# A change to a kernel

A Trainium2 kernel in raw Bass. Each change is traced through the code before it is run; then its result is given, and at the end why.

## The inputs

From the reference program:

~~~python
D_MODEL = 1024
BATCH = 1
SEQ = 256
DEPTH = 2
GRID_W = 64
CTX_LEN = 256
HEAD_DIM = 64
Q_BLOCK = 128
D_FF = 2816
N_MOD = 9
ROPE_BASE = 10000.0
EPS = 1e-6
NEG = -1e30
A_HEADS = 8
A_KV_HEADS = 2
A_WINDOW = 128
B_HEADS = 4
B_V_DIM = 2 * HEAD_DIM
C_HEADS = 8
C_Q_RANK = 768
C_KV_RANK = 256
C_NOPE = 64
C_ROPE = 32
C_V = 64
D_HEADS = 8
D_WIN_ROWS = 8
D_WIN_COLS = 16
N_EVEN = (DEPTH + 1) // 2
N_ODD = DEPTH // 2
AB_SPLITS = (A_HEADS * HEAD_DIM, B_HEADS * 2 * HEAD_DIM, A_KV_HEADS * HEAD_DIM, A_KV_HEADS * HEAD_DIM, B_HEADS * 2 * HEAD_DIM, B_HEADS * B_V_DIM)
AB_Q_WIDTH = AB_SPLITS[0] + AB_SPLITS[1]
AB_IN = sum(AB_SPLITS)
AB_OUT = A_HEADS * HEAD_DIM + B_HEADS * B_V_DIM
CD_SPLITS = (C_Q_RANK, D_HEADS * HEAD_DIM, C_KV_RANK + C_ROPE, D_HEADS * HEAD_DIM, D_HEADS * HEAD_DIM)
CD_Q_WIDTH = CD_SPLITS[0] + CD_SPLITS[1]
CD_IN = sum(CD_SPLITS)
CD_OUT = C_HEADS * C_V + D_HEADS * HEAD_DIM
NORM_EPS = 1e-6
D_FF_2 = 2752
A_HEADS_2 = 6
A_WIDTH = 384
def setup_inputs(seed=0):
    out = dict(first_inputs(seed))
    for name, value in second_inputs(seed + 1).items():
        if name != "x":
            out[name + "_2"] = value
    return out
def setup_inputs(seed=0):
    import zlib
    import numpy as np
    out = dict(_drawn_inputs(seed))
    spreads = {}
    factors = {'a_q_norm': 8.0,
     'a_k_norm': 8.0,
     'a_sink': 8.0,
     'b_q_norm': 4.565,
     'b_k_norm': 4.424,
     'b_lambda_q1': 6.615,
     'b_lambda_k1': 8.0,
     'b_lambda_q2': 5.075,
     'b_lambda_k2': 7.941,
     'c_q_a_norm': 8.0,
     'c_kv_a_norm': 5.801,
     'c_q_nope_norm': 8.0,
     'c_q_rope_norm': 8.0,
     'c_k_nope_norm': 8.0,
     'c_k_rope_norm': 8.0,
     'd_q_norm': 8.0,
     'd_k_norm': 8.0,
     'd_rpb': 3.79,
     'ffn1_norm_2': 2.958,
     'rwkv_k_k_2': 7.21,
     'rwkv_k_a_2': 4.365,
     'rwkv_ln_w_2': 5.464,
     'rwkv_ln_b_2': 8.0,
     'rwkv_vres_mu_2': 11.185,
     'rwkv_v0_2': 16.687,
     'dsa_kv_norm_2': 6.484,
     'ffn2_norm_2': 4.386,
     'final_norm_2': 7.886}
    for name, (base, spread) in spreads.items():
        noise = np.random.default_rng([zlib.crc32(name.encode()), seed]).standard_normal(out[name].shape)
        drawn = base * np.exp(spread * noise) if base else spread * noise
        out[name] = jnp.asarray(drawn.astype(out[name].dtype))
    for name, factor in factors.items():
        out[name] = (out[name] * factor).astype(out[name].dtype)
    return out
~~~

## The kernel

This version passes the check below. Parts that the changes do not touch are left out, as marked.

~~~python
from contextlib import ExitStack, contextmanager
import numpy as np
import concourse.bass as bass
from concourse import mybir
F32 = mybir.dt.float32
ALU = mybir.AluOpType
ACT = mybir.ActivationFunctionType
AX = mybir.AxisListType
P = 128
D = 1024
KD = D // P
T = 256
TC = 512
CH = 256
CHUNK = KD * CH
WEIGHT_SLOTS = 4
N_MOD = 9
# ... lines 18 to 23 stand in the diff
NEG = -1e30
TAKEN = -3e38
# ... lines 26 to 34 left out
LORA, MV = 9, 25
# ... lines 36 to 38 left out
def param_layout():
# ... lines 40 to 47 left out
    out, at = {}, 0
    for n, w in widths:
# ... lines 50 to 55 stand in the diff
SHARED2 = [("cosr", T), ("sinr", T), ("retm", 4 * 384), ("prodm", 512), ("levelm", LEVELS * 128), ("scanm", 768),
           ("causal", 2 * T)]
class Hand:
    def __init__(self, eng, plan):
        self.eng, self.plan = eng, plan
        self.wait_ge = eng.wait_ge
        self.seen, self.per = {}, {}
        self.turn, self.stages, self.per_turn = None, 0, {}
        self.job = {"A": 0, "V": 0, "chunk": 0, "split": 0}
    def next(self, sem, n=1):
        self.seen[sem] = self.seen.get(sem, 0) + n
        return self.seen[sem] if self.turn is None or not self.per.get(sem) else self.turn * self.per[sem] + self.seen[sem]
    @contextmanager
    def repeat(self, turns, jobs, per=None):
        per = per or {}
        before = dict(self.seen)
        with self.eng.Fori(0, turns) as i:
            self.turn, self.per, self.per_turn = i, per, jobs
            yield i
        for sem, n in self.seen.items():
            assert n - before.get(sem, 0) == per.get(sem, 0), (sem, n - before.get(sem, 0))
        self.turn = None
        for sem, n in per.items():
            self.seen[sem] += n * (turns - 1)
        for kind, n in jobs.items():
            self.job[kind] += n * (turns - 1)
# ... lines 82 to 95 stand in the diff
    def splits(self, chunk):
        return self._turns(chunk // WEIGHT_SLOTS + 2, "chunk")
    def uses(self, split):
        return split if self.turn is None else self.turn * self.per_turn["split"] + split
# ... lines 100 to 105 left out
def build(nc, A, stop=None):
# ... lines 107 to 109 left out
    with ctx:
        def sb(name, shape):
            return ctx.enter_context(nc.sbuf_tensor(name, shape, F32))
        def sem(name):
            return ctx.enter_context(nc.semaphore(name))
# ... lines 115 to 118 left out
        bmod = sb("bmod", [P, 2, 144])
        cT = sb("cT", [P, KD, 32])
# ... lines 121 to 128 left out
        arena = sb("arena", [P, ARENA])
# ... lines 130 to 132 left out
        h_lo = over("h_lo", arena_at, [P, KD, TC])
# ... lines 134 to 137 left out
        banks = {p: [ctx.enter_context(nc.psum_tensor(f"bank{p}{b}", [P, 512], F32)) for b in range(4)] for p in "AV"}
        full = {p: [sem(f"full_{p}{b}") for b in range(4)] for p in "AV"}
        freed = {p: [sem(f"freed_{p}{b}") for b in range(4)] for p in "AV"}
        landed = [sem(f"chunk_landed{s}") for s in range(WEIGHT_SLOTS)]
        used = [sem(f"chunk_used{s}") for s in range(WEIGHT_SLOTS)]
        s_par, s_x, s_tab, s_tab2 = sem("params_in"), sem("x_in"), sem("tables1_in"), sem("tables2_in")
        s_bias, s_biasroom, s_room = sem("biases_in"), sem("biases_room"), sem("tables2_room")
        s_out, s_vdone = sem("out_stored"), sem("out_ready")
        v_self, a_self, pe_self = sem("vector_step"), sem("scalar_step"), sem("tensor_step")
        v_pe, a_pe = sem("vector_made_operand"), sem("scalar_made_operand")
        v_a, a_v = sem("vector_made_for_scalar"), sem("scalar_made_for_vector")
# ... lines 149 to 154 stand in the diff
        def par(name, i=0, n=1, rows=slice(0, P)):
            at = PK[name][0] + i
            return pk[rows, at:at + n]
        cat = {}
# ... lines 159 to 177 left out
        squares, _ = room(0, KD, TC)
        silb, _end = room(20480, 4, TC)
        hid32, _end = room(_end, 2, TC)
        rsum, _ = room(22528, TC)
        assert _end <= 24064
        cond_rows, _ = room(0, 4, CH)
        side_mods, _ = room(24064, 4 * N_MOD * 4)
        side_rows, _ = room(24064 + 4 * N_MOD * 4, 2, CH)
        def groups(n):
            return [(0, 0)] if n == T else [(0, 0), (1, T)]
        def pe_norm(pe, n):
            pe.stage()
            j = pe.take("V")
            pe.wait_ge(freed["V"][j % 4], pe.opens(j))
            bank = banks["V"][j % 4]
            stream.let_go()
            for k in range(KD):
                if k % 2 == 0:
# ... lines 196 to 214 stand in the diff
                out = silb[:, k % 4, :] if split else hT[:, k, :]
                if affine:
                    for g, o in groups(n):
                        ins = act.eng.activation(out[:, o:o + T], out[:, o:o + T], ACT.Identity,
                                                 bias=mods[:, 8 * (affine - 1) + k, g:g + 1],
                                                 scale=mods[:, 8 * affine + k, g:g + 1])
                if split:
                    if affine:
                        ins.then_inc(a_self, 1)
                        act.wait_ge(a_self, act.next(a_self))
                    act.eng.activation(h_hi[:, k, 0:n], out[:, 0:n], ACT.Copy).then_inc(a_v, 1)
                else:
                    ins.then_inc(h_made, 1)
        def act_first(act, S, i):
            c, sp = plan[S["name"]]["chunk"] + i, plan[S["name"]]["split"] + i
            act.wait_ge(landed[c % WEIGHT_SLOTS], act.lands(c))
            act.wait_ge(split_used, act.uses(sp))
            act.eng.activation(S["hi"][:, i % 2, :], ring[:, c % WEIGHT_SLOTS, :], ACT.Copy).then_inc(hi_made, 1)
        def pool_rest(g, S, n):
            at = plan[S["name"]]
            for i in range(n):
                if i == 1:
                    g.wait_ge(h_made, at["h"])
                g.wait_ge(hi_made, at["split"] + i + 1)
# ... lines 239 to 251 left out
        def pe_split(pe, S, chunk, out, cols, tokens, rows=False, first=False):
# ... lines 253 to 266 left out
        def pe_split_tile(pe, S, chunk, c, w, n, first=False):
            j = pe.take("A")
            pe.wait_ge(freed["A"][j % 4], pe.opens(j))
            pe_split(pe, S, chunk, banks["A"][j % 4][0:w, 0:n], slice(c, c + w), slice(0, n),
                     first=first).then_inc(full["A"][j % 4], 1)
        def pe_split_rows(pe, S, chunk, c, w, n):
            for tt in range(n // P):
                j = pe.take("A")
# ... lines 275 to 288 stand in the diff
        def act_root(act, job, out, over, eps):
            act.wait_ge(full["V"][job % 4], act.fills(job))
            bank = banks["V"][job % 4]
# ... lines 292 to 300 stand in the diff
            v.wait_ge(v_self, v.next(v_self))
            for k in range(KD + 2 * bool(split)):
                if k < KD:
                    out = silb[:, k % 4, 0:n] if split else hT[:, k, 0:n]
                    if affine:
                        ins = v.eng.tensor_tensor(out, xT[:, k, 0:n], rsum[:, 0:n], ALU.mult)
                    else:
                        ins = v.eng.scalar_tensor_tensor(out, xT[:, k, 0:n], par(gain, k), rsum[:, 0:n], ALU.mult, ALU.mult)
                    if affine or split:
                        ins.then_inc(v_self, 1)
                        v.wait_ge(v_self, v.next(v_self))
                        v.eng.sem_inc(v_a, 1)
                    elif gain != "final":
                        ins.then_inc(h_made, 1)
                if split and k >= 2:
                    v.wait_ge(a_v, v.next(a_v))
                    v.eng.tensor_tensor(split["h_lo"][:, k - 2, 0:n], silb[:, (k - 2) % 4, 0:n], h_hi[:, k - 2, 0:n].bitcast(F32),
                                        ALU.subtract).then_inc(h_made, 1)
            if gain == "final":
                ins.then_inc(s_vdone, 1)
        class Stream:
            def __init__(self):
                self.pending, self.held = None, None
            def next(self, pe):
                c = pe.job["chunk"]
                pe.job["chunk"] += 1
                pe.wait_ge(landed[c % WEIGHT_SLOTS], pe.lands(c))
                self.pending, self.held = self.held, c % WEIGHT_SLOTS
                return ring[:, c % WEIGHT_SLOTS, :]
            def mm(self, pe, out, lhsT, rhs, start, stop):
                ins = pe.eng.matmul(out, lhsT, rhs, start=start, stop=stop)
                if self.pending is not None:
                    ins.then_inc(used[self.pending], 1)
                    self.pending = None
                return ins
            def let_go(self):
                self.pending, self.held = self.held, None
        stream = Stream()
        def by_k(chunk, kt=KD, w=CH):
            return chunk[:, 0:kt * w].rearrange("p (k c) -> p k c", k=kt)
        def segment(cols):
            out = []
            for c in range(0, cols, CH):
                tiles = [(q, min(P, cols - c - q)) for q in range(0, min(CH, cols - c), P)]
# ... lines 345 to 352 stand in the diff
                hi, lo = w
                a, b = rhs
                pairs = ((lo, a), (hi, b), (hi, a))
                for q, (l, r) in enumerate(pairs):
                    ins = pe.eng.matmul(out, l[wc], r, start=start and q == 0, stop=stop and q == 2)
                    if first and q == 0:
                        ins.then_inc(split_used, 1)
                return ins
            def run(cols):
# ... lines 362 to 368 stand in the diff
                    if kind == "down":
                        if jobs is None:
# ... lines 371 to 377 stand in the diff
                    pe.wait_ge(used[c % WEIGHT_SLOTS], pe.splits(c))
                    if kind == "down":
                        w = [m[:, b, :].rearrange("p (r c) -> p r c", r=2) for m in (w_hi, w_lo)]
                        for q, (_, rows) in enumerate(tiles):
                            r = slice(0, rows)
# ... lines 383 to 390 left out
                        continue
                    w = [m[:, b, :].rearrange("p (k c) -> p k c", k=KD) for m in (w_hi, w_lo)]
# ... lines 393 to 415 stand in the diff
                        for _, w in tiles:
                            j = act.take("A")
                            act.wait_ge(full["A"][j % 4], act.fills(j))
                            act.eng.activation(silb[0:w, j % 4, 0:n], banks["A"][j % 4][0:w, 0:n],
                                               ACT.Silu).then_inc(freed["A"][j % 4], 1)
                    if kind == "up":
                        for q, (_, w) in enumerate(tiles):
                            act.wait_ge(v_a, act.next(v_a))
# ... lines 424 to 451 stand in the diff
                        v.eng.tensor_tensor(hid_lo[0:w, at, 0:n], hid32[0:w, q, 0:n], hid_hi[0:w, at, 0:n].bitcast(F32),
                                            ALU.subtract).then_inc(v_self, 1)
                        v.wait_ge(v_self, v.next(v_self))
# ... lines 455 to 473 stand in the diff
            for q, (c, w, n) in enumerate(plan_):
                j = pe.take("A")
                pe.wait_ge(freed["A"][j % 4], pe.opens(j))
# ... lines 477 to 482 left out
        def pe_rows(pe, chunk, kt, c, w, n, lhs_of):
            for tt in range(n // P):
                j = pe.take("A")
                pe.wait_ge(freed["A"][j % 4], pe.opens(j))
# ... lines 487 to 490 left out
        def act_out(act, dst, rows=slice(0, P), width=None, func=ACT.Copy, bias=None, scale=1.0, skip=0):
            j = act.take("A")
            act.wait_ge(full["A"][j % 4], act.fills(j))
            bank = banks["A"][j % 4]
            src = bank[rows, skip:width]
            if len(dst.shape) == 3:
                src = src.rearrange("p (a b) -> p a b", a=dst.shape[1])
# ... lines 498 to 516 left out
                    for q in range(len(it["tiles"])):
                        ins = pe.eng.matmul(bank[:, 0:it["n"]], ones[it["size"]], sq[i % 2][:, q * it["n"]:(q + 1) * it["n"]],
                                            start=q == 0, stop=q == len(it["tiles"]) - 1)
# ... lines 520 to 522 left out
                for tile in it["tiles"]:
# ... lines 524 to 535 left out
                    rot[i - 1] = [base + q for q in range(len(items[i - 1]["tiles"]))]
                    base += len(items[i - 1]["tiles"])
            return norm, rot, base
        def act_heads(act, items, sq, rt):
            act.stage()
            norm, _, _ = heads_jobs(items, act.job["V"])
# ... lines 542 to 549 left out
                for q, tile in enumerate(items[i]["tiles"]):
# ... lines 551 to 559 left out
        def vec_heads(v, items, rt, inv_t, rot_t):
            v.stage()
            norm, rot, end = heads_jobs(items, v.job["V"])
# ... lines 563 to 570 left out
                    for q, tile in enumerate(it["tiles"]):
# ... lines 572 to 576 left out
                        elif q == len(it["tiles"]) - 1:
# ... lines 578 to 580 left out
                    for _ in it["tiles"]:
                        v.eng.sem_inc(v_pe, 1)
            def rotate(i):
                it = items[i]
                n = it["n"]
                for q, tile in enumerate(it["tiles"]):
                    v.wait_ge(full["V"][rot[i][q] % 4], v.fills(rot[i][q]))
                    bank = banks["V"][rot[i][q] % 4]
                    _, cos, sin = it["rot"]
                    v.eng.tensor_tensor(rot_t[:, 0:n], bank[:, 0:n], cat[sin][:, 0:n], ALU.mult).then_inc(freed["V"][rot[i][q] % 4], 1)
# ... lines 591 to 602 left out
        def item(tiles, n, size, over=None, gains=None, rot=None):
            return {"tiles": tiles, "n": n, "size": size, "over": over or size, "gains": gains, "rot": rot}
# ... lines 605 to 628 left out
        def pe_att(pe, gs, W, side=0):
            pe.stage()
            us = flat(gs)
            for st in att_steps(gs, side):
                u = st["front"]
                if u is not None:
                    for parts in us[u][2]["maps"]:
                        j = pe.take("V")
                        pe.wait_ge(freed["V"][j % 4], pe.opens(j))
                        bank = banks["V"][j % 4]
                        for i, (q, k) in enumerate(parts):
# ... lines 640 to 652 stand in the diff
                    j = pe.take("A")
                    pe.wait_ge(freed["A"][j % 4], pe.opens(j))
                    bank = banks["A"][j % 4]
                    pe.wait_ge(v_pe, pe.next(v_pe))
# ... lines 657 to 659 left out
                if st["group"] is not None:
                    g = st["group"]
                    pe.wait_ge(freed["A"][turned % 4], pe.frees(turned))
                    jo = pe.take("A")
                    pe.wait_ge(freed["A"][jo % 4], pe.opens(jo))
                    bank = banks["A"][jo % 4]
                    n = P * len(gs[g]["units"])
                    r = gs[g]["rows"]
                    for c, val in enumerate(gs[g]["vals"]):
                        ins = pe.eng.matmul(bank[r, 0:n], val, W["pT"][:, g % 2, c, 0:n], start=c == 0,
                                            stop=c == len(gs[g]["vals"]) - 1)
                    ins.then_inc(full["A"][jo % 4], 1)
# ... lines 672 to 684 stand in the diff
            act.stage()
            us = flat(gs)
            jobs, end = att_jobs(gs, act.job["A"], side)
            scores = act.job["V"]
            for st in att_steps(gs, side):
                u = st["front"]
                if st["rows"] is not None:
                    c, j = st["rows"], jobs["rows", st["rows"]]
                    act.job["chunk"] += 1
                    act.wait_ge(full["A"][j % 4], act.fills(j))
                    act.eng.activation(side_rows[:, c % 2, :], banks["A"][j % 4][:, 0:CH], ACT.Copy).then_inc(freed["A"][j % 4], 1)
                if u is not None:
                    un = us[u][2]
                    for m in range(len(un["maps"])):
                        act.wait_ge(v_a, act.next(v_a))
# ... lines 700 to 733 left out
        def vec_att(v, gs, W, side=0):
            v.stage()
            us = flat(gs)
            jobs, end = att_jobs(gs, v.job["A"], side)
            v.job["chunk"] += side
            for u in range(len(us) + DEEP - 1):
# ... lines 740 to 765 left out
                if done >= 0:
# ... lines 767 to 771 left out
                    st = W["st"]
# ... lines 773 to 847 left out
        bias1, _ = room(16000, 16, T)
# ... lines 849 to 902 left out
        gate, s1 = room(s1, 3, T)
# ... lines 904 to 920 left out
        U, _ = room(s3 - 2 * 12 * P, 384)
        SA, _ = room(s3 - 2 * 12 * P + 384, 384)
        S, _ = room(s3 - 2 * 12 * P + 768, 2, 192)
# ... lines 924 to 949 left out
        def pe_mod(pe):
            pe.stage()
            stream.let_go()
            pe.wait_ge(a_pe, pe.next(a_pe))
            jm = pe.take("V")
# ... lines 955 to 961 stand in the diff
                    j = pe.take("A")
                    pe.wait_ge(freed["A"][j % 4], pe.opens(j))
                    for k in range(KD):
                        g = slice(32 * (k % 4), 32 * (k % 4) + 32)
# ... lines 966 to 969 left out
                for c, j in enumerate(jobs):
                    pe.wait_ge(freed["A"][j % 4], pe.frees(j))
                    for t in range(2):
                        ins = stream.mm(pe, banks["V"][jm % 4][:, bass.ds(i * 16 + 4 * c + 2 * t, 2)],
                                        cond_rows[:, c, t * P:(t + 1) * P], cat["sel"], True, True)
                ins.then_inc(mod_turn, 1)
# ... lines 976 to 982 stand in the diff
                    act.wait_ge(full["A"][j % 4], act.fills(j))
                    act.eng.activation(cond_rows[:, c, :], banks["A"][j % 4][:, 0:CH], ACT.Copy).then_inc(freed["A"][j % 4], 1)
# ... lines 985 to 1000 stand in the diff
            pe.stage()
            for c in range(KD):
                if c % 2 == 0:
                    w = by_k(stream.next(pe))
                p = "A" if c < 4 else "V"
                j = pe.take(p)
                pe.wait_ge(freed[p][j % 4], pe.opens(j))
# ... lines 1008 to 1033 left out
        def act_mix0(act):
            act.stage()
            items = rope_items0()
            norm, _, _ = heads_jobs(items, act.job["V"])
# ... lines 1038 to 1099 left out
        def act_mix1(act):
            act.stage()
            items = items1a()
            norm, _, _ = heads_jobs(items, act.job["V"])
# ... lines 1104 to 1117 left out
            norm, _, _ = heads_jobs(items, act.job["V"])
# ... lines 1119 to 1165 left out
        def pe_mix2(pe, l):
            S2 = SPLIT2[l]
            def tiles(chunks, width=P):
# ... lines 1169 to 1363 left out
        def act_mix2(act, l):
            def tiles(first, n):
# ... lines 1366 to 1451 left out
        def vec_mix2(v, l):
            E = v.eng
            a0 = v.job["A"]
            first = a0 + 4 + LORA
# ... lines 1456 to 1485 left out
                E.tensor_scalar(w2[:, t, :], bank[:, 0:T], 1e-24, None, ALU.max).then_inc(freed["V"][j % 4], 1)
# ... lines 1487 to 1540 left out
                E.tensor_tensor(k_[:, t, :], bank[:, 0:T], v_[:, t, :], ALU.mult).then_inc(freed["V"][j % 4], 1)
# ... lines 1542 to 1557 left out
            for lev in range(LEVELS):
# ... lines 1559 to 1570 left out
                for m in ([Xh, XTh] if lev < LEVELS - 1 else [XTh]):
                    for q in range(3):
# ... lines 1573 to 1575 left out
                        dst = m[:, 2 * q:2 * q + 2, :]
                        E.tensor_tensor(dst, dst, bank[:, :].rearrange("p (a b) -> p a b", a=2), ALU.add).then_inc(freed["V"][j % 4], 1)
# ... lines 1578 to 1592 left out
                    E.tensor_copy(dst[o, :], bank[o, 0:384]).then_inc(freed["V"][j % 4], 1)
# ... lines 1594 to 1602 left out
                    E.tensor_tensor(S1, bank[:, 0:192], S[:, ci % 2, :], ALU.add).then_inc(freed["V"][j % 4], 1)
# ... lines 1604 to 1617 left out
                E.scalar_tensor_tensor(yr[:, t, :], bank[:, 0:T], -1.0 / 64, yr[:, t, :], ALU.mult, ALU.add).then_inc(freed["V"][j % 4], 1)
# ... lines 1619 to 1651 left out
            v.wait_ge(a_v, v.next(a_v))
            E.tensor_tensor(yT[:, 6:8, 0:T], yT[:, 6:8, 0:T], sg[:, :, :], ALU.mult).then_inc(v_self, 1)
            v.wait_ge(v_self, v.next(v_self))
            v.eng.sem_inc(v_pe, 1)
# ... lines 1656 to 1662 left out
        def _(eng):
            pe = Hand(eng, plan)
            plan["writer"] = pe
            for p in "AV":
                for b in range(4):
                    eng.sem_inc(freed[p][b], 1)
            eng.wait_ge(s_par, 16 * 4)
            pe.wait_ge(v_pe, pe.next(v_pe))
            j = pe.take("V")
            pe.wait_ge(freed["V"][j % 4], pe.opens(j))
            bank = banks["V"][j % 4]
# ... lines 1674 to 1686 stand in the diff
                pe_norm(pe, TC)
                pe_mix0(pe)
            ffn("f0b", TC, F1)
            ffn("f1a", TC, F1)
# ... lines 1691 to 1705 left out
        def _(eng):
            act = Hand(eng, plan)
            for dst, src in ((pk, "pack"), (const, "const"), (bmod, "bmod"), (cT, "cT")):
                eng.dma_start(dst[:], A[src]).then_inc(s_par, 16)
            eng.dma_start(xT[:], A["xT"]).then_inc(s_x, 16)
            eng.dma_start(shared[:, 0:sum(w for _, w in SHARED)], A["tab1"]).then_inc(s_tab, 16)
            eng.wait_ge(s_par, 16 * 4)
            act.wait_ge(v_a, act.next(v_a))
            eng.activation(small[:, 5:7], small[:, 5:7], ACT.Exp).then_inc(a_v, 1)
            eng.activation(cT[:], cT[:], ACT.Silu).then_inc(a_self, 1)
            act.wait_ge(a_self, act.next(a_self))
# ... lines 1717 to 1728 stand in the diff
                act.stage()
            ffn("f0b", TC, F1, 7)
            ffn("f1a", TC, F1, 1)
# ... lines 1732 to 1746 left out
        def _(eng):
# ... lines 1748 to 1751 left out
            v.eng.tensor_tensor(small[:, 3:4], lam[:, 2:3], lam[:, 3:4], ALU.mult).then_inc(v_pe, 1)
            eng.tensor_scalar(small[:, 4:5], par("sub"), 1.0 - LAM_INIT, None, ALU.mult)
            j = v.take("V")
            v.wait_ge(full["V"][j % 4], v.fills(j))
            bank = banks["V"][j % 4]
            eng.tensor_copy(small[:, 5:7], bank[:, 0:2]).then_inc(freed["V"][j % 4], 1)
            v.wait_ge(freed["V"][j % 4], v.frees(j))
            eng.sem_inc(v_a, 1)
            v.wait_ge(a_v, v.next(a_v))
            eng.tensor_tensor(small[:, 7:8], small[:, 5:6], small[:, 6:7], ALU.subtract).then_inc(v_self, 1)
            v.wait_ge(v_self, v.next(v_self))
# ... lines 1763 to 1783 stand in the diff
                eng.sem_inc(s_biasroom, 1)
                vec_mix1(v)
                eng.sem_inc(s_room, 1)
            ffn("f1b", T, F1, 7, None, 8)
            if on("g0a"):
                eng.wait_ge(s_tab2, 16)
            for l in range(2):
# ... lines 1791 to 1794 left out
                ffn(f"g{l}b", T, F2, None, f"n2_{l}", None)
            if on("end"):
                vec_norm(v, T, None, "final")
        @block.gpsimd
# ... lines 1799 to 1804 stand in the diff
                eng.dma_start(bias1, A["bias"]).then_inc(s_bias, 16)
# ... lines 1806 to 1808 left out
            for l in range(2):
                if on(f"mix{2 + l}"):
                    pool_rest(g, SPLIT2[l], 14)
                    first = plan[f"mix{2 + l}"] + 30 + (12 if l else 9) + 6
                    g.wait_ge(v_g, g.next(v_g))
                    for lev in range(LEVELS):
                        if lev:
                            g.wait_ge(full["A"][(first + 3 * lev - 1) % 4], g.fills(first + 3 * lev - 1))
# ... lines 1817 to 1821 left out
        def _(eng):
            for s in range(WEIGHT_SLOTS):
                eng.sem_inc(used[s], 1)
# ... lines 1825 to 1847 left out
def _columns(chunks, w, width=CH):
    kt = w.shape[0] // P
    for c in range(0, w.shape[1], width):
        part = w[:, c:c + width]
        out = np.zeros((P, kt, width), np.float32)
        out[:, :, :part.shape[1]] = part.reshape(kt, P, -1).transpose(1, 0, 2)
        flat = np.zeros((P, CHUNK), np.float32)
        flat[:, :kt * width] = out.reshape(P, -1)
        chunks.append(flat)
def _rows(chunks, w):
    for r in range(0, w.shape[0], CH):
        out = np.zeros((2, P, D), np.float32)
# ... lines 1860 to 1870 stand in the diff
    heads = np.arange(512).reshape(8, 64)
# ... lines 1872 to 1878 stand in the diff
            pairs = np.concatenate([np.concatenate([heads[h], heads[h + 4]]) for h in range(4)])
            _columns(ch, np.concatenate([aq[:, pairs], bq, ak, bk, av, bv], axis=1))
            _columns(ch, I["w_mod"][1])
            _columns(ch, I["ab_w_out"][0])
# ... lines 1883 to 1922 left out
    for n, value in (("one", 1.0), ("eps", EPS), ("gn_eps", GN_EPS)):
# ... lines 1924 to 1962 left out
def _tables():
# ... lines 1964 to 1966 left out
    first = np.concatenate([am, *_axial(16), *_axial(8)], axis=1).astype(f32)
# ... lines 1968 to 1995 left out
def layout(inputs):
    I = {n: np.asarray(a) for n, a in inputs.items()}
    first, second = _tables()
# ... lines 1999 to 2010 left out
    A = {n: nc.dram_tensor(f"in_{n}", a.shape, F32, kind="ExternalInput").ap() for n, a in arrays.items()}
# ... lines 2012 to 2016 left out
~~~

## The check

Each version is built for the chip and then run in the instruction-level simulator with its race detector on. The run must end, and the outputs must be finite and agree with the reference within bounds. A version can fail by a data race, a semaphore race, a deadlock, NaN or inf, wrong values, a read of memory that it has not written, or a refusal by the build. The simulator fills memory that was never written with NaN and refuses most reads of bytes that still belong to an earlier tile.

## Change 1, to the kernel above

~~~diff
--- before.py
+++ after.py
@@ -18,6 +18,9 @@
 F1, F2 = 2816, 2752
 SEG = 1024
 SEG_TURNS = 2
+BESIDE = 8
+MOD_FIRST = 3
+MOD_CH = D // CH
 FR = mybir.dt.float32r
 EPS = 1e-6
 GN_EPS = 64e-5
@@ -50,6 +53,9 @@
         out[n] = (at, w)
         at += w
     return out, at
+def beside(cols):
+    n = 2 * -(-cols // CH)
+    return [1 + (0 < q <= BESIDE - n) for q in range(n)]
 CONST = [("ident", 128), ("ones128", 128), ("ones64", 128), ("ones32", 128), ("rot32", 128), ("rot16", 128),
          ("rot8", 128), ("sel", 2)]
 SHARED = [("amask", 512), ("cosh", TC), ("sinh", TC), ("cosm", TC), ("sinm", TC)]
@@ -82,14 +88,14 @@
     def take(self, pool):
         self.job[pool] += 1
         return self.job[pool] - 1
-    def _turns(self, value, kind="A"):
+    def _turns(self, value, kind):
         return value if self.turn is None else self.turn * (self.per_turn[kind] // 4) + value
-    def opens(self, job):
-        return self._turns(job // 4 + 1)
-    def fills(self, job):
-        return self._turns(job // 4 + 1)
-    def frees(self, job):
-        return self._turns(job // 4 + 2)
+    def opens(self, job, pool="A"):
+        return self._turns(job // 4 + 1, pool)
+    def fills(self, job, pool="A"):
+        return self._turns(job // 4 + 1, pool)
+    def frees(self, job, pool="A"):
+        return self._turns(job // 4 + 2, pool)
     def lands(self, chunk):
         value = 16 * (chunk // WEIGHT_SLOTS + 1)
         return value if self.turn is None else self.turn * (4 * self.per_turn["chunk"]) + value
@@ -149,6 +155,7 @@
         v_g, g_pe = sem("vector_made_for_pool"), sem("pool_made_operand")
         mod_turn = sem("modulation_turn")
         x_made, h_made = sem("x_tiles_made"), sem("h_tile_made")
+        side_read = sem("side_modulation_read")
         head_summed = sem("index_head_summed")
         split_used, hi_made = sem("split_used"), sem("leading_part_made")
         plan = {"writer": None}
@@ -196,19 +203,20 @@
                     pe.wait_ge(a_pe, pe.next(a_pe))
                 ins = stream.mm(pe, bank[:, 0:n], ones[128], squares[:, k, 0:n], k == 0, k == KD - 1)
             ins.then_inc(full["V"][j % 4], 1)
-        FFN = {"h_lo": h_lo}
+        FFN = {"h_lo": h_lo, "ahead": 0}
+        FFN_SIDE = {"h_lo": h_lo, "ahead": 1}
         SPLIT0 = {"name": "split0", "hi": w_hi, "h_lo": over("mix0_h_lo", arena_at + 4 * 16384, [P, KD, TC]),
                   "lo": [over("mix0_w_lo0", arena_at + 4 * (ARENA - CHUNK), [P, CHUNK]),
                          over("mix0_w_lo1", arena_at + 4 * 20480, [P, CHUNK])]}
         def act_norm(act, n, affine, split=None):
             act.stage()
-            if split is FFN:
-                act_hi(act, 0)
+            if split in (FFN, FFN_SIDE):
+                act_hi(act, split["ahead"], 0)
             for k in range(0, KD, 2):
                 act.wait_ge(x_made, act.next(x_made))
                 act.eng.activation(squares[:, k:k + 2, 0:n], xT[:, k:k + 2, 0:n], ACT.Square).then_inc(a_pe, 1)
             act_root(act, act.take("V"), rsum[:, 0:n], D, par("eps"))
-            if split and split is not FFN:
+            if split and split not in (FFN, FFN_SIDE):
                 act_first(act, split, 0)
             for k in range(KD if affine or split else 0):
                 act.wait_ge(v_a, act.next(v_a))
@@ -275,14 +283,14 @@
                 pe.wait_ge(freed["A"][j % 4], pe.opens(j))
                 pe_split(pe, S, chunk, banks["A"][j % 4][:, 0:w], slice(c, c + w), slice(tt * P, tt * P + P),
                          rows=True).then_inc(full["A"][j % 4], 1)
-        def act_hi(act, ahead):
-            c, sp = act.job["chunk"] + ahead, act.job["split"] + ahead
+        def act_hi(act, ahead, split):
+            c, sp = act.job["chunk"] + ahead, act.job["split"] + split
             act.wait_ge(landed[c % WEIGHT_SLOTS], act.lands(c))
             if sp:
                 act.wait_ge(split_used, act.uses(sp))
             act.eng.activation(w_hi[:, sp % 2, :], ring[:, c % WEIGHT_SLOTS, :], ACT.Copy).then_inc(hi_made, 1)
-        def vec_lo(v, ahead):
-            c, sp = v.job["chunk"] + ahead, v.job["split"] + ahead
+        def vec_lo(v, ahead, split):
+            c, sp = v.job["chunk"] + ahead, v.job["split"] + split
             v.wait_ge(hi_made, v.next(hi_made))
             v.eng.tensor_tensor(w_lo[:, sp % 2, :], ring[:, c % WEIGHT_SLOTS, :], w_hi[:, sp % 2, :].bitcast(F32),
                                 ALU.subtract).then_inc(used[c % WEIGHT_SLOTS], 1)
@@ -292,9 +300,9 @@
             act.eng.activation(out, bank[:, 0:out.shape[1]], ACT.Sqrt, bias=eps, scale=1.0 / over).then_inc(freed["V"][job % 4], 1)
         def vec_norm(v, n, affine=None, gain=None, split=None):
             v.stage()
-            if split is FFN:
+            if split in (FFN, FFN_SIDE):
                 v.seen[hi_made] = v.job["split"]
-                vec_lo(v, 0)
+                vec_lo(v, split["ahead"], 0)
             j = v.take("V")
             v.wait_ge(freed["V"][j % 4], v.frees(j))
             v.eng.reciprocal(rsum[:, 0:n], rsum[:, 0:n]).then_inc(v_self, 1)
@@ -345,8 +353,28 @@
                 out += [("gate", tiles), ("up", tiles)]
             return out + [("down", [(q, min(P, cols - c - q)) for q in range(0, min(CH, cols - c), P)])
                           for c in range(0, cols, CH)]
-        PER_SEG = {"A": 12, "V": 12, "chunk": 12, "split": 12}
-        def pe_ffn(pe, n, f):
+        def per_segment(side):
+            return {"A": 12 + 2 * BESIDE * side, "V": 12, "chunk": 12 + BESIDE * side, "split": 12}
+        def sides(cols, side):
+            return (beside(cols) if side else []) + [0] * 12
+        def pe_side_rows(pe):
+            w = by_k(stream.next(pe))
+            j = pe.take("A")
+            pe.wait_ge(freed["A"][j % 4], pe.opens(j))
+            for k in range(KD):
+                g = slice(32 * (k % 4), 32 * (k % 4) + 32)
+                ins = stream.mm(pe, banks["A"][j % 4][g, 0:CH], cT[:, k, :], w[:, k, :], k < 4, k >= 4)
+            ins.then_inc(full["A"][j % 4], 1)
+            return j
+        def pe_side_sums(pe, rows, i):
+            pe.wait_ge(freed["A"][rows % 4], pe.frees(rows))
+            j = pe.take("A")
+            pe.wait_ge(freed["A"][j % 4], pe.opens(j))
+            for t in range(2):
+                ins = stream.mm(pe, banks["A"][j % 4][:, 2 * t:2 * t + 2], side_rows[:, i % 2, t * P:(t + 1) * P],
+                                cat["sel"], True, True)
+            ins.then_inc(full["A"][j % 4], 1)
+        def pe_ffn(pe, n, f, side=False):
             pe.stage()
             h_tiles = [pe.next(h_made) for _ in range(KD)]
             def products(out, w, wc, rhs, start, stop, first):
@@ -362,7 +390,14 @@
                 hidden_at = 0
                 jobs = None
                 chunks = segment(cols)
+                waiting, turned = [], 0
                 for i, (kind, tiles) in enumerate(chunks):
+                    for q, rows in enumerate(waiting):
+                        if q == 0:
+                            stream.let_go()
+                        pe_side_sums(pe, rows, turned)
+                        turned += 1
+                    waiting = [pe_side_rows(pe) for _ in range(sides(cols, side)[i])]
                     c, b = pe.job["chunk"], pe.job["split"] % 2
                     pe.job["chunk"] += 1
                     pe.job["split"] += 1
@@ -371,7 +406,7 @@
                             jobs = []
                             for p in "AAAAVVVV":
                                 j = pe.take(p)
-                                pe.wait_ge(freed[p][j % 4], pe.opens(j))
+                                pe.wait_ge(freed[p][j % 4], pe.opens(j, p))
                                 jobs.append((p, j))
                             hidden_at = 0
                         pe.wait_ge(v_pe, pe.next(v_pe))
@@ -393,23 +428,39 @@
                     p = "A" if kind == "gate" else "V"
                     for q, (col, width) in enumerate(tiles):
                         j = pe.take(p)
-                        pe.wait_ge(freed[p][j % 4], pe.opens(j))
+                        pe.wait_ge(freed[p][j % 4], pe.opens(j, p))
                         for k in range(KD):
                             if i == 0 and q == 0:
                                 pe.wait_ge(h_made, h_tiles[k])
                             ins = products(banks[p][j % 4][0:width, 0:n], w, (slice(0, P), k, slice(col, col + width)),
                                            [m[:, k, 0:n] for m in (h_hi, h_lo)], k == 0, k == KD - 1, q == 0 and k == 0)
                         ins.then_inc(full[p][j % 4], 1)
-            with pe.repeat(SEG_TURNS, PER_SEG, {v_pe: 4}):
+            with pe.repeat(SEG_TURNS, per_segment(side), {v_pe: 4}):
                 run(SEG)
             run(f - SEG_TURNS * SEG)
-        def act_ffn(act, n, f):
+        def act_ffn(act, n, f, side=False):
             act.stage()
             def run(cols, end):
                 at, chunks = 0, segment(cols)
+                b = sides(cols, side)
+                rows, turned = 0, 0
                 for i, (kind, tiles) in enumerate(chunks):
+                    for _ in range(b[i - 1] if i else 0):
+                        j = act.take("A")
+                        act.wait_ge(full["A"][j % 4], act.fills(j))
+                        at_ = 4 * (MOD_FIRST * MOD_CH + turned)
+                        dst = side_mods[:, at_ + 4 * BESIDE * SEG_TURNS:at_ + 4 * BESIDE * SEG_TURNS + 4] if act.turn is None else \
+                            side_mods[:, bass.ds(act.turn * (4 * BESIDE) + at_, 4)]
+                        act.eng.activation(dst, banks["A"][j % 4][:, 0:4], ACT.Copy).then_inc(freed["A"][j % 4], 1)
+                        turned += 1
+                    for _ in range(b[i]):
+                        j = act.take("A")
+                        act.wait_ge(full["A"][j % 4], act.fills(j))
+                        act.eng.activation(side_rows[:, rows % 2, :], banks["A"][j % 4][:, 0:CH], ACT.Copy).then_inc(freed["A"][j % 4], 1)
+                        rows += 1
+                    act.job["chunk"] += b[i]
                     if not end or i < len(chunks) - 1:
-                        act_hi(act, 1)
+                        act_hi(act, 1 + (b[i + 1] if i < len(chunks) - 1 else b[0]), 1)
                     act.job["chunk"] += 1
                     act.job["split"] += 1
                     if kind == "gate":
@@ -424,28 +475,32 @@
                             act.eng.activation(hid_hi[0:w, at, 0:n], hid32[0:w, q, 0:n], ACT.Copy).then_inc(a_v, 1)
                             at += 1
                 act.job["A"] += 4
-            with act.repeat(SEG_TURNS, PER_SEG, {v_a: 8}):
+            with act.repeat(SEG_TURNS, per_segment(side), {v_a: 8}):
                 run(SEG, False)
             run(f - SEG_TURNS * SEG, True)
-        def vec_ffn(v, n, f, m):
+        def vec_ffn(v, n, f, m, side=False):
             v.stage()
             def run(cols, end):
                 at, chunks = 0, segment(cols)
-                a0 = v.job["A"]
+                b = sides(cols, side)
                 for i, (kind, tiles) in enumerate(chunks):
+                    v.job["chunk"] += b[i]
+                    v.job["A"] += b[i] + (b[i - 1] if i else 0)
                     if not end or i < len(chunks) - 1:
-                        vec_lo(v, 1)
+                        vec_lo(v, 1 + (b[i + 1] if i < len(chunks) - 1 else b[0]), 1)
                     v.job["chunk"] += 1
                     v.job["split"] += 1
+                    if kind == "gate":
+                        gates = [v.take("A") for _ in tiles]
                     if kind != "up":
                         continue
                     for q, (_, w) in enumerate(tiles):
-                        jv, ja = v.take("V"), v.take("A")
+                        jv, ja = v.take("V"), gates[q]
                         v.wait_ge(freed["A"][ja % 4], v.frees(ja))
-                        v.wait_ge(full["V"][jv % 4], v.fills(jv))
+                        v.wait_ge(full["V"][jv % 4], v.fills(jv, "V"))
                         v.eng.tensor_tensor(hid32[0:w, q, 0:n], silb[0:w, ja % 4, 0:n], banks["V"][jv % 4][0:w, 0:n],
                                             ALU.mult).then_inc(freed["V"][jv % 4], 1)
-                        v.wait_ge(freed["V"][jv % 4], v.frees(jv))
+                        v.wait_ge(freed["V"][jv % 4], v.frees(jv, "V"))
                         v.eng.sem_inc(v_a, 1)
                     for q, (_, w) in enumerate(tiles):
                         v.wait_ge(a_v, v.next(a_v))
@@ -455,19 +510,19 @@
                         at += 1
                     v.eng.sem_inc(v_pe, 1)
                 add_to_x(v, [("A", v.take("A")) for _ in range(4)] + [("V", v.take("V")) for _ in range(4)], n, m, end)
-            with v.repeat(SEG_TURNS, PER_SEG, {hi_made: 12, a_v: 8, v_self: 8}):
+            with v.repeat(SEG_TURNS, per_segment(side), {hi_made: 12, a_v: 8, v_self: 8}):
                 run(SEG, False)
             run(f - SEG_TURNS * SEG, True)
         def add_to_x(v, jobs, n, m, last):
             for c, (p, j) in enumerate(jobs):
-                v.wait_ge(full[p][j % 4], v.fills(j))
+                v.wait_ge(full[p][j % 4], v.fills(j, p))
                 bank = banks[p][j % 4]
                 for g, o in groups(n):
                     s = 0.5 if m is None else 1.0 if m == "one" else mods[:, 8 * m + c, g:g + 1]
                     ins = v.eng.scalar_tensor_tensor(xT[:, c, o:o + T], bank[:, o:o + T], s, xT[:, c, o:o + T],
                                                      ALU.mult, ALU.add)
                 ins.then_inc(freed[p][j % 4], 1)
-                v.wait_ge(freed[p][j % 4], v.frees(j))
+                v.wait_ge(freed[p][j % 4], v.frees(j, p))
                 if last and c % 2:
                     v.eng.sem_inc(x_made, 1)
         def pe_tiles(pe, chunk, kt, plan_, rhs_of, first=False):
@@ -640,13 +695,7 @@
                             ins = pe.eng.matmul(bank[:, 0:us[u][2]["nk"]], q, k, start=i == 0, stop=i == len(parts) - 1)
                         ins.then_inc(full["V"][j % 4], 1)
                 if st["rows"] is not None:
-                    w = by_k(stream.next(pe))
-                    jr = pe.take("A")
-                    pe.wait_ge(freed["A"][jr % 4], pe.opens(jr))
-                    for k in range(KD):
-                        g = slice(32 * (k % 4), 32 * (k % 4) + 32)
-                        ins = stream.mm(pe, banks["A"][jr % 4][g, 0:CH], cT[:, k, :], w[:, k, :], k < 4, k >= 4)
-                    ins.then_inc(full["A"][jr % 4], 1)
+                    jr = pe_side_rows(pe)
                 if st["turned"] is not None:
                     u = st["turned"]
                     un = us[u][2]
@@ -672,13 +721,7 @@
                 if st["turned"] is not None:
                     turned = j
                 if st["sums"] is not None:
-                    pe.wait_ge(freed["A"][rows % 4], pe.frees(rows))
-                    js = pe.take("A")
-                    pe.wait_ge(freed["A"][js % 4], pe.opens(js))
-                    for t in range(2):
-                        ins = pe.eng.matmul(banks["A"][js % 4][:, 2 * t:2 * t + 2], side_rows[:, st["sums"] % 2, t * P:(t + 1) * P],
-                                            cat["sel"], start=True, stop=True)
-                    ins.then_inc(full["A"][js % 4], 1)
+                    pe_side_sums(pe, rows, st["sums"])
                 if st["rows"] is not None:
                     rows = jr
         def act_att(act, gs, W, side=0):
@@ -955,7 +998,7 @@
             pe.wait_ge(freed["V"][jm % 4], pe.opens(jm))
             if stream.pending is not None:
                 stream.mm(pe, banks["V"][jm % 4][0:32, 0:32], cT[:, 0, :], cT[:, 0, :], True, True)
-            with pe.repeat(9, {"A": 4, "chunk": 4}) as i:
+            with pe.repeat(MOD_FIRST, {"A": 4, "chunk": 4}) as i:
                 jobs = []
                 for c in range(4):
                     w = by_k(stream.next(pe))
@@ -976,7 +1019,7 @@
             pe.eng.sem_inc(full["V"][jm % 4], 1)
         def act_mod(act):
             act.stage()
-            with act.repeat(9, {"A": 4, "chunk": 4}):
+            with act.repeat(MOD_FIRST, {"A": 4, "chunk": 4}):
                 for c in range(4):
                     j = act.take("A")
                     act.job["chunk"] += 1
@@ -985,16 +1028,18 @@
         def vec_mod(v):
             v.stage()
             j = v.take("V")
-            v.wait_ge(mod_turn, v.next(mod_turn, N_MOD))
-            vec_mods(v, 0, banks["V"][j % 4][:, 0:144])
+            v.wait_ge(mod_turn, v.next(mod_turn, MOD_FIRST))
+            vec_mods(v, 0, banks["V"][j % 4], 0, MOD_FIRST)
             v.eng.sem_inc(freed["V"][j % 4], 1)
-        def vec_mods(v, l, src):
+        def vec_mods(v, l, src, first, end):
             m2 = mods[:, :, :].rearrange("p a b -> p (a b)")
-            v.eng.tensor_tensor(m2, src, bmod[:, l, :], ALU.add).then_inc(v_self, 1)
+            r = slice(16 * first, 16 * end)
+            v.eng.tensor_tensor(m2[:, r], src[:, r], bmod[:, l, r], ALU.add).then_inc(v_self, 1)
             v.wait_ge(v_self, v.next(v_self))
             for m, add, mul in ((1, 1.0, 1.0), (4, 1.0, 1.0), (7, 1.0, 1.0), (2, 0.0, 0.5), (8, 0.0, 0.5)):
-                seg = m2[:, 16 * m:16 * m + 16]
-                ins = v.eng.tensor_scalar(seg, seg, add, mul, ALU.add, ALU.mult)
+                if first <= m < end:
+                    seg = m2[:, 16 * m:16 * m + 16]
+                    ins = v.eng.tensor_scalar(seg, seg, add, mul, ALU.add, ALU.mult)
             ins.then_inc(v_self, 1)
             v.wait_ge(v_self, v.next(v_self))
         def pe_out(pe, n, rhs_of):
@@ -1674,13 +1719,13 @@
             eng.matmul(bank[:, 0:2], ones[128], small[:, 2:4], start=True, stop=True).then_inc(full["V"][j % 4], 1)
             def splits_from(pe, name):
                 plan[name] = {"chunk": pe.job["chunk"], "split": pe.job["split"], "h": pe.seen[h_made] + KD}
-            def ffn(name, n, f):
+            def ffn(name, n, f, side=False):
                 if on(name):
                     pe_norm(pe, n)
-                    pe_ffn(pe, n, f)
+                    pe_ffn(pe, n, f, side)
             if on("mod0"):
                 pe_mod(pe)
-            ffn("f0a", TC, F1)
+            ffn("f0a", TC, F1, True)
             if on("mix0"):
                 eng.wait_ge(s_tab, 16)
                 splits_from(pe, "split0")
@@ -1717,12 +1762,12 @@
             if on("mod0"):
                 eng.sem_inc(a_pe, 1)
                 act_mod(act)
-            def ffn(name, n, f, m):
+            def ffn(name, n, f, m, side=False):
                 if on(name):
-                    act_norm(act, n, m, split=FFN)
-                    act_ffn(act, n, f)
+                    act_norm(act, n, m, split=FFN_SIDE if side else FFN)
+                    act_ffn(act, n, f, side)
             eng.wait_ge(s_x, 16)
-            ffn("f0a", TC, F1, 1)
+            ffn("f0a", TC, F1, 1, True)
             if on("mix0"):
                 act_norm(act, TC, 4, SPLIT0)
                 act_mix0(act)
@@ -1763,21 +1808,25 @@
             eng.tensor_scalar(small[:, 1:2], small[:, 7:8], LAM_INIT, -1.0, ALU.add, ALU.mult).then_inc(v_self, 1)
             v.wait_ge(v_self, v.next(v_self))
             eng.wait_ge(s_x, 16)
-            def ffn(name, n, f, affine, gain, m):
+            def ffn(name, n, f, affine, gain, m, side=False):
                 if on(name):
-                    vec_norm(v, n, affine, gain, split=FFN)
-                    vec_ffn(v, n, f, m)
+                    vec_norm(v, n, affine, gain, split=FFN_SIDE if side else FFN)
+                    vec_ffn(v, n, f, m, side)
             if on("mod0"):
                 vec_mod(v)
             eng.sem_inc(x_made, KD // 2)
-            ffn("f0a", TC, F1, 1, None, 2)
+            ffn("f0a", TC, F1, 1, None, 2, True)
             if on("mix0"):
                 eng.wait_ge(s_tab, 16)
+                j = v.job["A"] - 5
+                v.wait_ge(freed["A"][j % 4], v.frees(j))
+                vec_mods(v, 0, side_mods, MOD_FIRST, N_MOD)
+                eng.sem_inc(side_read, 1)
                 vec_norm(v, TC, 4, split=SPLIT0)
                 vec_mix0(v)
             ffn("f0b", TC, F1, 7, None, 8)
             if on("mod1"):
-                vec_mods(v, 1, side_mods)
+                vec_mods(v, 1, side_mods, 0, N_MOD)
             ffn("f1a", TC, F1, 1, None, 2)
             if on("mix1"):
                 vec_norm(v, TC, 4)
@@ -1799,6 +1848,7 @@
         def _(eng):
             g = Hand(eng, plan)
             if on("mix0"):
+                g.wait_ge(side_read, 1)
                 pool_rest(g, SPLIT0, 9)
             if on("mix1"):
                 eng.wait_ge(s_biasroom, 1)
@@ -1860,11 +1910,15 @@
         part = w[r:r + CH]
         out.reshape(-1, D)[:part.shape[0]] = part
         chunks.append(out.transpose(1, 0, 2).reshape(P, -1))
-def _ffn(chunks, g, u, d):
+def _ffn(chunks, g, u, d, side=None):
     for s in range(0, g.shape[1], SEG):
-        for c in range(s, min(s + SEG, g.shape[1]), CH):
-            _columns(chunks, g[:, c:c + CH])
-            _columns(chunks, u[:, c:c + CH])
+        n = min(SEG, g.shape[1] - s)
+        before = beside(n) if side else []
+        for q, c in enumerate(range(s, s + n, CH)):
+            for i, w in enumerate((g, u)):
+                for _ in range(before[2 * q + i] if side else 0):
+                    chunks.append(side.pop(0))
+                _columns(chunks, w[:, c:c + CH])
         _rows(chunks, d[s:s + SEG])
 def _stream(I):
     ch = []
@@ -1872,7 +1926,9 @@
     for l in range(2):
         if l == 0:
             _columns(ch, I["w_mod"][0])
-        _ffn(ch, I["ffn1_w_gate"][l], I["ffn1_w_up"][l], I["ffn1_w_down"][l])
+            side = ch[MOD_FIRST * MOD_CH:]
+            del ch[MOD_FIRST * MOD_CH:]
+        _ffn(ch, I["ffn1_w_gate"][l], I["ffn1_w_up"][l], I["ffn1_w_down"][l], None if l else side)
         if l == 0:
             w = I["ab_w_in"][0]
             aq, bq, ak, av, bk, bv = np.split(w, np.cumsum([512, 512, 128, 128, 512]), axis=1)
~~~

### Trace

1. The diff, in order.
- `BESIDE`, `MOD_FIRST`, `MOD_CH` and `beside(cols)` are new.
- `opens`/`fills`/`frees` take a pool.
- New semaphore `side_read`.
- `FFN` gains `ahead`, and `FFN_SIDE` is added. `act_hi`/`vec_lo` take separate chunk and split offsets.
- `per_segment`, `sides`, `pe_side_rows` and `pe_side_sums` are new. They touch A banks, `side_rows` and ring slots.
- `pe_ffn`, `act_ffn` and `vec_ffn` interleave side work; `add_to_x` passes its pool.
- `pe_att` calls the two helpers.
- The modulation loops run 3 turns instead of 9, and `vec_mods` takes a range.
- f0a runs with `side`. Vector reads `side_mods` at mix0, and Pool waits on `side_read`.
- The host stream moves 24 modulation chunks into the first feed-forward.

2. Counts. `beside(1024)` has n=8 and gives eight ones. The tail is 2816-2048=768, n=6, giving [1,2,2,1,1,1], sum 8. Two turns plus the tail make 24. `w_mod` has 9216 columns, so 36 chunks, of which 3*4=12 stay in the modulation loop and 24 are moved. `_ffn` pops by `before[2*q+i]`. Before the third segment 8 chunks remain, so `side` is still true, and the last pop empties it at the last position. Chunk order agrees with the kernel.

3. Loop arithmetic. A jobs per turn: 8 gates + 4 down + 16 side = 28, and 28//4=7. V: 12, giving 3. Chunks: 12+8=20, so `lands` adds 80 per turn, 16*5. All are multiples of 4, so slots repeat. Is any V wait inside the loop still using the A stride? `pe.opens(j, p)`, `v.fills(jv, "V")`, `v.frees(jv, "V")` and the two in `add_to_x` all carry the pool. Scalar's loop waits are all on A. This closes.

4. Are job numbers equal on the three engines? PE at i takes sums b[i-1], rows b[i], then gates. Scalar takes in the same order. Vector adds `b[i] + (b[i - 1] if i else 0)` and then takes `gates` at the gate chunk, keeping them for the up chunk. Tail: 16+6+4=26 on both PE and Vector. Semaphore counts checked by `repeat` (v_pe 4, v_a 8, hi_made 12, a_v 8, v_self 8) are unchanged, because side code never calls the `next` of `Hand`.

5. `silb[.., j % 4]` used to rotate only through gates. Can a later gate overwrite a live one? The two gates of a pair have consecutive jobs, so different slots. Scalar at the up chunk waits `v_a` once per tile, raised after `v.wait_ge(freed["V"]...)`, so after the multiply. Only one pair is ever live.

6. Ring, first trip. Chunk 12 is a side, 13 gate, 14 side, 15 up, 16 side, 17 gate. The norm's `act_hi` with ahead 1 takes chunk 13. At i=0 Scalar's chunk is 13 and `1 + b[1]`=2 gives 15. Chunk 15 needs 11 used, which is released no later than the norm's first `stream.mm`. Chunk 16 needs 12 used: PE at i=1 does `let_go` and the sums matmul, which needs only the row copy that Scalar makes at i=0 before `act_hi`. No cycle.

7. Ring, tail, numbered from c0 (chunk 52, slot 0): c0 side, c1 gate, c2 c3 sides, c4 up, c5 c6, c7 gate, c8, c9 up. Scalar at i=0 waits for c4, which needs c0 used, from PE's sums at i=1. PE gets there after gate c1, whose halves were prepared at the end of the preceding turn (`b[0]`=1 in both runs). Those sums use A job 3, whose bank Vector's add freed. PE then needs job 5, slot 1, freed by the silu of gate job 1, which follows Scalar's wait on c4, already satisfied. Scalar at i=1 waits for c7, needing c3 used: PE's first sums at i=2 let c3 go after row copy 4, which precedes that `act_hi`. c2 is released by the first matmul of c3. At i=2 Scalar wants c9, needing c5, released by the rows of c6. No cycle.

8. `used` gets increments from PE (sides) and Vector (splits). On slot 0, c0's increment precedes the load of c4, which precedes Vector's subtract of c4. Ordered, one per load. `let_go` only at q==0 leaves no pending release lost, and `held` is None at the loop's end as at its start.

9. `side_rows` has two slots. In the tail, rows c2 and c3 are indices 1 and 2, slots 1 and 0. Scalar copies the sum of c0 (full from PE) before writing slot 0 again. At i=2 both sums are awaited before indices 3 and 4 are written. PE reads with `turned` 0,1,2 in the same parity. Safe.

10. `side_mods` columns: turn 0 writes 48..79, turn 1 80..111, and the tail adds 64 for 112..143. With modulation bank columns 0..47 that is all 144. Vector's mix0 read takes 48:144, all written. `v.job["A"] - 5` is the job before four downs, and PE's i=6 sum is exactly that. Scalar copies in order, so earlier copies are finished; the Trainium skill calls its queue strict FIFO.

11. Is m 0..2 enough for f0a? It uses `affine` 1 and m=2, thus blocks 0, 1, 2. Blocks 4, 7, 8 get their constants in the second call, before the mix0 norm. `ins` is bound in both ranges.

12. `cond_rows` shares arena 0 with `squares`. Scalar's squares wait `x_made`, raised after `vec_mod`, which waits for all 3 `mod_turn` increments. `side_mods` begins at 24064, above `silb` and `hid32`, and must already survive f0b. `side_rows` ends at 24720. The placement of `hid_*` and `w_*` is left out; four 4096-element pieces after `h_lo` would end at 20480, where `silb` starts, but this is not printed.

13. Pool's `SPLIT0` low part may cover `side_mods`. It waits `side_read`, raised after `vec_mods` waited for its own completion. Scalar's later attention writes to `side_mods` come after the norm, which needs Vector after its read.

14. `split in (FFN, FFN_SIDE)` compares dictionaries. The shared `h_lo` is one object, `ahead` differs, and `SPLIT0` has more keys, so no tensor comparison decides anything. None is not in it.

15. `pe_att` now sends its sums through `stream.mm`. The rows' first matmul has already cleared `pending`, so no extra increment. Quadrant outputs with `k < 4` start and `k >= 4` stop are the same independent regions as in `pe_mod`; the Trainium skill says first-matmul clearing acts per bank and quadrant. The A count at mix0 is 12+56+26=94, against 36+24+10=70 before, and later stages compute from it.

16. Weighing: no fault followed from the printed lines. The riskiest access is the tail's pair of side chunks in a four-slot ring, closed by row copies standing before `act_hi` and by `let_go` before the sums. A dynamic `bass.ds` on the `side_mods` view and the unseen arena placement leave a small residue. The forecast is a pass.

Verdict before the run: it passes the check (chance of passing: 85 in 100).

### Result

The version passed the check.

## Why change 1 passed

A near version failed with a data race:

~~~text
RaceCondition: Single-core race (core 0)
WRITE(mix0_w_lo0_56) without proper synchronization with prior op READ(arena) which is DVE instruction #152, but this WRITE is only synchronized with DVE instructions through #151.
Prior Instruction I-20191 : DVE TensorTensor wait:S[freed_A1]>=24 out=[dt.float32@mods_set+48:[[144, 128], [1, 96]]] in=[dt.float32@arena_set+24112:[[25616, 128], [1, 96]], dt.float32@bmod_set+48:[[288, 128], [1, 96]]] op=AluOpType.add  update:S[vector_step]++1
[cut]
~~~

From that version to this one:

~~~diff
--- before.py
+++ after.py
@@ -156,4 +156,5 @@
         mod_turn = sem("modulation_turn")
         x_made, h_made = sem("x_tiles_made"), sem("h_tile_made")
+        side_read = sem("side_modulation_read")
         head_summed = sem("index_head_summed")
         split_used, hi_made = sem("split_used"), sem("leading_part_made")
@@ -1821,4 +1822,5 @@
                 v.wait_ge(freed["A"][j % 4], v.frees(j))
                 vec_mods(v, 0, side_mods, MOD_FIRST, N_MOD)
+                eng.sem_inc(side_read, 1)
                 vec_norm(v, TC, 4, split=SPLIT0)
                 vec_mix0(v)
@@ -1847,4 +1849,5 @@
             g = Hand(eng, plan)
             if on("mix0"):
+                g.wait_ge(side_read, 1)
                 pool_rest(g, SPLIT0, 9)
             if on("mix1"):
~~~

The tightest place is the reuse of arena space at mix0. `side_mods` starts at element 24064 and Vector's second `vec_mods` reads 96 elements from 24112. With the row of 25616 elements in the message, `mix0_w_lo0` at `ARENA - CHUNK` covers 23568 to 25615, so Pool's first low part lands on them.

In the printed lines of `pool_rest`, Pool's first turn waits only for `hi_made`; `h_made` is awaited at `i == 1`. `hi_made` comes from Scalar's `act_first`, which follows squares released by `x_made`. Vector raises that in `add_to_x`, before `vec_mods`. Nothing there orders Pool after the read.

`eng.sem_inc(side_read, 1)` stands after `vec_mods`, which has waited on `v_self` for its add, and `g.wait_ge(side_read, 1)` stands before `pool_rest(g, SPLIT0, 9)`. The near version lacks exactly these lines and the semaphore. Its message names I-20191, the add reading `arena_set+24112`, as DVE #152, with the write of `mix0_w_lo0_56` synchronized only through #151.

The deciding rule is from the code and message: an overwrite on another engine needs a semaphore path from the read's completion. The Trainium skill's overview likewise says that engines synchronize only through semaphores.

The trace in hindsight. The forecast was right. Step 13 decided it: it named the overlap and closed it with `side_read`. Step 16 ranked the four-slot ring as riskiest, while the near run points to step 13's access. The recount agrees with the message: 94 A jobs give job 89, bank 1, and 89//4+2=24, the printed `S[freed_A1]>=24`. Step 12's arena layout rested on left-out lines and a guess; step 13's "may cover" is confirmed by the message's row of 25616. The pass settles, for the simulator, the doubts about `bass.ds` and arena placement; a chip run is not run.

To carry over. When a change makes one engine read a shared arena at a later point, compute which overlapping buffers other engines write next, and follow each writer's first-trip waits back to see whether any comes after that read's completion.
